# A change to a kernel

A Trainium2 kernel in raw Bass. Each change is traced through the code before it is run; then its result is given, and at the end why.

## The inputs

From the reference program:

~~~python
D_MODEL = 1024
BATCH = 1
SEQ = 256
DEPTH = 2
N_HEADS_MLA = 8
MLA_QK_NOPE = 64
MLA_QK_ROPE = 32
MLA_V = 64
MLA_Q_RANK = 768
MLA_KV_RANK = 256
MLA_QK = MLA_QK_NOPE + MLA_QK_ROPE
N_HEADS_SB = 8
SB_HEAD = 64
N_HEADS_MOBA = 8
MOBA_HEAD = 64
MOBA_BLOCK = 256
MOBA_TOPK = 3
MOBA_Q_CHUNK = 32
Q_BLOCK = 128
ROPE_THETA = 500000.0
PARTIAL_ROPE_DIM = MOBA_HEAD // 4
D_FF = 4 * D_MODEL
N_BRANCH = 3
EPS = 1e-6
NEG_INF = -1e30
W_MLA = N_HEADS_MLA * MLA_V
W_SB = N_HEADS_SB * SB_HEAD
W_MOBA = N_HEADS_MOBA * MOBA_HEAD
IN_SPLITS = (MLA_Q_RANK, MLA_KV_RANK, MLA_QK_ROPE, 3 * W_SB, 3 * W_MOBA, N_BRANCH * D_MODEL)
D_IN = sum(IN_SPLITS)
SPLIT_POINTS = [int(v) for v in np.cumsum(IN_SPLITS)[:-1]]
N_A_LAYERS = DEPTH // 2
N_B_LAYERS = DEPTH - N_A_LAYERS
N_DENSE = (DEPTH + 1) // 2
N_MOE = DEPTH // 2
ROPE_THETA_2 = 10000.0
LN_EPS = 1e-5
DN_ALPHA = (2.0 * DEPTH) ** 0.25
DN_BETA = (8.0 * DEPTH) ** -0.25
RET_HEADS = 4
RET_DK = D_MODEL // RET_HEADS
NSA_HEADS = 16
def setup_inputs(seed=0):
    out = dict(first_inputs(seed))
    for name, value in second_inputs(seed + 1).items():
        if name != "x":
            out[name + "_2"] = value
    return out
def setup_inputs(seed=0):
    import zlib
    import numpy as np
    out = dict(_drawn_inputs(seed))
    spreads = {}
    factors = {'norm1_g': 3.93,
     'q_norm_g': 8.0,
     'kv_norm_g': 8.0,
     'ret_gn_g_2': 17.796,
     'cmp_k_pe_2': 8.0,
     'cmp_k_w1_2': 2.858,
     'cmp_v_pe_2': 3.748}
    for name, (base, spread) in spreads.items():
        noise = np.random.default_rng([zlib.crc32(name.encode()), seed]).standard_normal(out[name].shape)
        drawn = base * np.exp(spread * noise) if base else spread * noise
        out[name] = __import__('jax').numpy.asarray(drawn.astype(out[name].dtype))
    for name, factor in factors.items():
        out[name] = (out[name] * factor).astype(out[name].dtype)
    return out
~~~

## The kernel

This version passes the check below. Parts that the changes do not touch are left out, as marked.

~~~python
from contextlib import ExitStack
import numpy as np
import concourse.bass as bass
from concourse import mybir
F32 = mybir.dt.float32
F32R = mybir.dt.float32r
BF16 = mybir.dt.bfloat16
I32 = mybir.dt.int32
ALU = mybir.AluOpType
ACT = mybir.ActivationFunctionType
AX = mybir.AxisListType.X
P = 128
S = 256
NT = S // P
# ... lines 15 to 22 left out
KB = D // P
HD = 64
NH = 8
Q_RANK, KV_RANK, ROPE = 768, 256, 32
MLA_QK = 96
# ... lines 28 to 37 left out
CMP_LEN, CMP_STRIDE, N_CMP, CMP_HID = 32, 16, 15, 256
# ... lines 39 to 44 left out
FIRST_MODS = 16
FIRST_LOADS = [m for n in (2, 0) for u in range(4) for m in (4 * n + u, 4 * n + 4 + u)]
def modulation_schedule():
    chunks, after, own = [(0, "b", i * 512, i * 512) for i in range(4)], [-2] * FIRST_MODS, [True] * FIRST_MODS
# ... lines 49 to 72 left out
HEAD_GROUPS = [(0, 0, NH), (1, 0, NH // 2), (1, NH // 2, NH // 2)]
# ... lines 74 to 123 left out
    def at(self, name, more=0):
        v = self.n.get(name, 0) + more
        for reg, stride in self.loops:
            if stride.get(name):
                v = reg * stride[name] + v
        return v
    def add(self, name, k=1):
        self.n[name] = self.n.get(name, 0) + k
# ... lines 132 to 169 left out
    before, loops = dict(c.n), c.loops
# ... lines 171 to 183 left out
def program(nc, a, consts, decays, out):
    ctx = ExitStack()
    with ctx:
        def sb(name, shape, dt=F32):
            return ctx.enter_context(nc.sbuf_tensor(name, shape, dt))
        def sem(name):
            return ctx.enter_context(nc.semaphore(name))
# ... lines 191 to 198 left out
        yh = sb("yh", [P, KB, S], F32R)
        yl = sb("yl", [P, KB, S], F32R)
# ... lines 201 to 205 left out
        att = sb("att", [P, 6144])
        rope_tab = sb("rope_tab", [P, NT, 2 * (16 + 8)])
        st = sb("st", [P, 160])
        nmax = sb("nmax", [P, 32])
        rsum = sb("rsum", [P, 32])
# ... lines 211 to 216 left out
        ps = ctx.enter_context(nc.psum_tensor("ps", [P, 8, 512], F32))
        with ExitStack() as attentions:
            proj = attentions.enter_context(nc.sbuf_tensor("proj", [P, NT, 2560], F32))
            qT = attentions.enter_context(nc.sbuf_tensor("qT", [P, NH, S], F32))
            kT = attentions.enter_context(nc.sbuf_tensor("kT", [P, NH, S], F32))
# ... lines 222 to 244 left out
        job_ready = sem("job_ready")
        job_act = sem("job_act")
        job_dve = sem("job_dve")
        src_ready = sem("src_ready")
        vec_ready = sem("vec_ready")
# ... lines 250 to 255 stand in the diff
        comb_ready = sem("comb_ready")
        comb_free = sem("comb_free")
        gain_a_ready, gain_b_ready = sem("gain_a_ready"), sem("gain_b_ready")
# ... lines 259 to 277 left out
        first_raw = [b.rearrange("p j n -> p (j n)")[:, i * USIZE:(i + 1) * USIZE] for b, n in ((proj[:, :, :], 5), (qT[:, :, :], 2), (kT[:, :, :], 2))
                     for i in range(n)]
        first_raw += [b[:, i * USIZE:(i + 1) * USIZE] for b, first, n in ((att, 1, 5), (mod_a, 0, 2)) for i in range(first, first + n)]
        c_rows = att[:, 0:1024].rearrange("p (k s) -> p k s", k=KB)
        sb_qkv = mod_b[:, :].rearrange("p (t n) -> p t n", t=NT)
        mb_qkv = proj[:, :, 1024:2560]
# ... lines 284 to 294 stand in the diff
        act_tmp = att[:, 0:1024].rearrange("p (t n) -> p t n", t=NT)
        hidden = att[:, 1024:2048].rearrange("p (t n) -> p t n", t=NT)
        xth = yh[:, :, :].rearrange("p k s -> p (k s)").rearrange("p (t n) -> p t n", t=NT)
        xtl = yl[:, :, :].rearrange("p k s -> p (k s)").rearrange("p (t n) -> p t n", t=NT)
        cos_mla, sin_mla = rope_tab[:, :, 0:16], rope_tab[:, :, 16:32]
        cos_mb, sin_mb = rope_tab[:, :, 32:40], rope_tab[:, :, 40:48]
        ret_S0 = att[:, 0:1024].rearrange("p (h k) -> p h k", h=RET_H)
        ret_S1 = att[:, 1024:1536].rearrange("p (h k) -> p h k", h=RET_H)
# ... lines 303 to 306 left out
        CW = NSA_G * N_CMP
# ... lines 308 to 323 left out
        CH = NH * N_CMP
# ... lines 325 to 328 left out
        NSA_GROUPS = [(s, kind, t, h0, n) for s in range(2) for kind in range(2) for t, h0, n in HEAD_GROUPS]
# ... lines 330 to 340 left out
        def bank_order(n):
            return [h for odd in range(2) for h in range(odd, n, 2)]
        def units_of(k_rows):
            return k_rows // (UROWS * P)
        def pe_program(pe, c):
            def clear(e):
                e.wait_ge(t_lo, c.at("t", 2))
                e.wait_ge(job_act, c.at("job_a", 1))
                e.wait_ge(job_dve, c.at("job_d", 1))
# ... lines 350 to 352 left out
            def source(e):
                c.add("src")
                e.wait_ge(src_ready, c.at("src"))
            def unit(e, lhs, tiles, k0, banks, width, first, last, blocks=UROWS, at=0):
# ... lines 357 to 370 left out
                mm.then_inc(unit_used, 1)
# ... lines 372 to 388 left out
            def by_tile(e, lhs, group, between={}, tell=False):
                for t in range(NT):
                    for i, (k0, banks, width, first, last, blocks, at) in enumerate(group):
# ... lines 392 to 394 left out
                        if t == 0:
                            if last and tell:
                                mm.then_inc(tile_used, 1)
                            continue
                        mm.then_inc(unit_used, 1)
# ... lines 400 to 403 left out
                def piece(e):
                    source(e)
                    for b in range(0, KB, 4):
                        bank = 6 + c.parity("t")
                        e.wait_ge(t_lo, c.at("t", 1))
                        for j in range(4):
                            tr = e.transpose(ps[:, bank, j * P:(j + 1) * P], src(t, b + j), ident)
                        tr.then_inc(t_ready, 1)
                        c.add("t")
# ... lines 413 to 449 left out
            def turned(e):
                e.wait_ge(t_lo, c.at("t", 2))
# ... lines 452 to 461 left out
            def side_turn(e, src, blocks):
                e.wait_ge(job_act, c.at("job_a", 1))
                e.wait_ge(job_dve, c.at("job_d", 1))
                turn(e, src, blocks)
            def sum_modulation(e):
                n = c.n.get("mod", 0)
                e.wait_ge(t_lo, c.at("t", 2))
                e.wait_ge(job_dve, c.at("job_d", 1))
# ... lines 470 to 473 left out
            def wide_turns(src, at, d, first, n=2):
                def piece(e):
                    for h in range(first, first + 2 * n, 2):
                        def fill(e, bank):
                            for j in range(2):
                                for t in range(NT):
                                    tr = e.transpose(ps[0:d, bank, (j * NT + t) * P:(j * NT + t + 1) * P],
                                                     src[:, t, at + (h + j) * d:at + (h + j + 1) * d], ident)
                            return tr
                        side_job(e, fill)
                return piece
            def side_scores(g, paired):
# ... lines 486 to 491 stand in the diff
                                 mask.broadcast_to([P, per, w]), start=True, stop=False)
                    for j in range(n):
                        h = h0 + j
                        if paired:
                            rows_ = slice(h % 2 * HD, h % 2 * HD + HD)
                            mm = e.matmul(ps[:, 4 + j % 2, j // 2 * w:(j // 2 + 1) * w],
                                          qT[rows_, h // 2, t * P:(t + 1) * P], kT[rows_, h // 2, 0:w],
                                          start=False, stop=j >= n - 2)
                        else:
                            mm = e.matmul(ps[:, 4 + j // per, j % per * w:(j % per + 1) * w],
                                          qT[0:MLA_QK, h, t * P:(t + 1) * P], kT[0:MLA_QK, h, 0:w],
                                          start=False, stop=j % per == per - 1)
                    mm.then_inc(score_ready, 1)
                return piece
            def side_turns(g):
                def piece(e):
                    c.add("prob")
                    e.wait_ge(prob_ready, c.at("prob"))
                    for half in range(2):
                        def fill(e, bank):
                            for j in range(4):
                                at = (half * 4 + j) * P
                                tr = e.transpose(ps[:, bank, j * P:(j + 1) * P], side_p[g % 2][:, at:at + P], ident)
                            return tr
                        side_job(e, fill)
# ... lines 517 to 538 stand in the diff
                        c.add("prob")
                        e.wait_ge(prob_ready, c.at("prob"))
                    else:
                        e.wait_ge(job_act, c.at("job_a", 1))
                        e.wait_ge(job_dve, c.at("job_d", 1))
# ... lines 544 to 548 left out
                    for h in range(NH) if g == 0 else range(4 * g - 4, 4 * g):
                        rows_ = slice(h % 2 * HD, h % 2 * HD + HD)
                        if g == 0:
                            out_ = ps[:, 4 + h % 2, h // 2 * P:(h // 2 + 1) * P]
                            mm = e.matmul(out_, kT[rows_, h // 2, P:S], qT[rows_, h // 2, P:S], start=False, stop=h > 5)
                        else:
                            out_ = ps[:, 4 + h % 2, h // 2 % 2 * S:(h // 2 % 2 + 1) * S]
                            mm = e.matmul(out_, kT[rows_, h // 2, 0:P], qT[rows_, h // 2, :], start=False, stop=h % 4 > 1)
                    mm.then_inc(score_ready, 1)
                return piece
            def stick_sums(g):
                def piece(e):
                    source(e)
                    for b in range(2):
                        mm = e.matmul(ps[:, 4 + b, :], k_("minus_from"), stick_keep[g][:, b * 512:(b + 1) * 512],
                                      start=True, stop=g == 0)
                        if g:
                            at = (4 * b + 2 * g - 2) * P
                            past = stick_keep[0][:, at:at + 2 * P].rearrange("p (h k) -> p h k", h=2)
                            mm = e.matmul(ps[:, 4 + b, :].rearrange("p (h k) -> p h k", h=2)[:, :, P:S], k_("minus"), past,
                                          start=False, stop=True)
                    mm.then_inc(score_ready, 1)
                return piece
            def stick_outputs(v):
                def piece(e):
# ... lines 574 to 586 stand in the diff
                s, kind, t, h0, n = NSA_GROUPS[i]
                bank = 2 * (i % 2)
                if i > 1:
# ... lines 590 to 595 left out
                for j in range(n):
                    place_ = j % 2 * per + j // 2
                    head = s * NH + h0 + bank_order(n)[place_]
                    rows_ = slice(head % 2 * HD, head % 2 * HD + HD)
                    at = place_ % per * P * (t + 1)
                    mm = e.matmul(ps[:, bank + j % 2, at:at + P * (t + 1)], qT[rows_, head // 2, t * P:(t + 1) * P],
                                  kT[rows_, kind * NSA_G + head // 4, 0:P * (t + 1)], start=False, stop=j >= n - 2)
                mm.then_inc(score_ready, 1)
# ... lines 604 to 612 left out
            def own_outputs(e, i):
                s, kind, t, h0, n = NSA_GROUPS[i]
                e.wait_ge(job_act, c.at("job_a", -1 if i < NSA_STEPS - 1 else 1))
                e.wait_ge(job_dve, c.at("job_d", -1 if i < NSA_STEPS - 1 else 1))
# ... lines 617 to 619 left out
                for place_, h in enumerate(bank_order(n)):
                    head = s * NH + h0 + h
                    at = (3 + 2 * kind) * 256 + head // 4 * HD
                    for b in range(t + 1):
                        w = slice((place_ * (t + 1) + b) * P, (place_ * (t + 1) + b + 1) * P)
                        mm = e.matmul(ps[:, 4 + t, (h0 + h) * HD:(h0 + h + 1) * HD], own_pT[i % 2][:, w],
                                      proj[:, b, at:at + HD], start=b == 0, stop=b == t)
                if h0 + n == NH:
                    mm.then_inc(pv_ready, 1)
            def cmp_scores(e, t):
                for pair in range(NH):
                    at = (t * NH + pair) * 2 * N_CMP
                    mm = e.matmul(ps[:, 4, at:at + 2 * N_CMP], qT[:, pair, t * P:(t + 1) * P],
                                  kc[:, pair // 2].rearrange("p o n -> p (o n)"), start=True, stop=True)
                if t == NT - 1:
                    mm.then_inc(score_ready, 1)
# ... lines 636 to 715 left out
            def turn_hidden(e, kind):
                e.wait_ge(evac_dve, c.at("chunk", 2))
                if kind is RELU2:
                    e.wait_ge(job_dve, c.at("job_d", 1))
# ... lines 720 to 767 left out
            def layer(e, l):
                base = c.n.get("unit", 0)
                lat, X, Y = proj[:, :, 0:1056], (xh, xl, P), (yh, yl, P)
                def at(w, *pieces):
                    c.weave.setdefault(base + SIDE + w, []).extend(pieces)
                def lat_turns(first):
                    def piece(e):
                        if first == 0:
                            source(e)
                        side_turn(e, lambda t, b: lat[:, t, (first + b) * P:(first + b + 1) * P], 4)
# ... lines 778 to 785 left out
                    def piece(e):
                        source(e)
                        side_turn(e, lambda t, b: work[:, t, (4 * half + b) * P:(4 * half + b + 1) * P], 4)
# ... lines 789 to 795 left out
                at(3, sum_modulation)
# ... lines 797 to 799 left out
                at(14, stick_scores(2))
                at(15, keys_ready, wide_turns(k_cat, 0, MLA_QK, 0))
                at(17, stick_sums(2), wide_turns(k_cat, 0, MLA_QK, 4))
# ... lines 803 to 824 stand in the diff
                    at(ATT_UNITS - SIDE + 8 * n + 16, sum_modulation)
                first_chunk(e, lambda t, b: work[:, t, b * P:(b + 1) * P], X, 352)
                for _ in range(2):
# ... lines 828 to 833 left out
                chunk(e, Y, NT, KV_RANK, k0=6)
                chunk(e, Y, NT, KV_RANK, k0=6)
# ... lines 836 to 842 stand in the diff
                        for _ in range(2):
                            chunk(e, X, NT, D)
# ... lines 845 to 859 left out
            def retention(e):
# ... lines 861 to 863 left out
                def at(i, *pieces):
                    c.weave.setdefault(i, []).extend(pieces)
# ... lines 866 to 873 left out
                def scores(e):
# ... lines 875 to 879 left out
                    for h in range(RET_H):
                        for b in range(2):
                            mm = e.matmul(ps[:, 7, h * P:(h + 1) * P], kT[:, 2 * h + b, P:S],
                                          qT[:, 2 * h + b, P:S], start=b == 0, stop=b == 1)
                    mm.then_inc(score_ready, 1)
# ... lines 885 to 936 left out
                def at(i, *pieces):
                    c.weave.setdefault(base + i, []).extend(pieces)
# ... lines 939 to 1066 left out
                        def piece(e):
                            if t == 0:
                                c.add("out")
                                e.wait_ge(out_lo, c.at("out"))
                            e.wait_ge(comb_free, c.at("comb", 1))
                            w = slice(n * 512, (n + 1) * 512)
                            e.matmul(ps[:, 4 + t, :], onehotT[b][:, t * P:(t + 1) * P], eh[:, w], start=True, stop=False)
                            e.matmul(ps[:, 4 + t, :], onehotT[b][:, t * P:(t + 1) * P], el[:, w], start=False,
                                     stop=True).then_inc(comb_ready, 1)
                            c.add("comb")
# ... lines 1077 to 1149 left out
        def act_program(act, c):
# ... lines 1151 to 1197 left out
            def turn(e, hi, blocks, tiles=NT, by_tile=()):
                if by_tile:
                    for t, b in ((t, b) for t in by_tile for b in range(0, blocks, 4)):
# ... lines 1201 to 1203 left out
                        e.activation(hi[:, b:b + 4, t * P:(t + 1) * P], ps[:, bank, :].rearrange("p (b s) -> p b s", b=4),
                                     ACT.Copy).then_inc(t_hi, 1)
                    return
                for b in range(0, blocks, 2):
# ... lines 1208 to 1210 left out
                    e.activation(hi[:, b:b + 2, :].rearrange("p b s -> p (b s)"), ps[:, bank, 0:2 * tiles * P],
                                 ACT.Copy).then_inc(t_hi, 1)
            def jobs(e, copies):
                for copy in copies:
                    side = c.parity("job")
                    c.add("job")
                    if side == 0:
                        e.wait_ge(job_ready, c.at("job"))
                        copy(e, 6).then_inc(job_act, 1)
# ... lines 1220 to 1227 left out
            def root_of_squares(e, sources):
# ... lines 1229 to 1235 left out
                for i in range(0, len(sources), NT):
                    r = e.activation(st[:, 8 + i:8 + i + NT], st[:, i:i + NT], ACT.Sqrt, bias=k_("eps"),
                                     scale=1.0 / sources[i].shape[-1])
# ... lines 1239 to 1241 left out
            def half_square(e, t, n):
                e.drain()
                e.activation(att[:, 5120:5632], x[:, t, n * 512:(n + 1) * 512], ACT.Square,
                             accum_out=st[:, 2 * n + t:2 * n + t + 1])
# ... lines 1246 to 1248 left out
            def tile_root(e, t):
# ... lines 1250 to 1252 left out
                e.activation(st[:, 8 + t:9 + t], st[:, 2 + t:3 + t], ACT.Sqrt, bias=st[:, 26 + t:27 + t],
                             scale=1.0 / D).then_inc(act_ready, 1)
# ... lines 1255 to 1279 left out
                        nothing_to_read(e)
                        turn(e, xh, KB, by_tile=(0,))
            def wide_copies(dst, d, first):
# ... lines 1283 to 1299 stand in the diff
                                          for half in range(2)])
            def stick_soft(g):
                def piece(e):
                    soft = stick_p[g]
                    c.add("score")
                    e.wait_ge(score_ready, c.at("score"))
                    e.activation(soft, scores_at, ACT.Abs)
                    e.drain().then_inc(act_ready, 1)
                    e.activation(soft, soft, ACT.Exp, scale=-1.0)
                    e.drain()
                    e.activation(soft, soft, ACT.Ln, bias=1.0).then_inc(act_ready, 1)
                return piece
            def stick_exponential(g):
                def piece(e):
                    c.add("score")
                    vec(e)
                    e.activation(stick_p[g], stick_lb, ACT.Exp).then_inc(prob_ready, 1)
# ... lines 1317 to 1322 left out
            def own_attention(e):
                c.add("score")
                def exponentials(i):
                    s, kind, t, h0, n = NSA_GROUPS[i]
# ... lines 1327 to 1329 left out
                    for place_, h in enumerate(bank_order(n)):
                        span = slice(place_ * w, (place_ + 1) * w)
                        ex = e.activation(own_p[i % 2][:, span], sc[:, span], ACT.Exp, scale=0.125,
                                          bias=nmax[:, at + place_:at + place_ + 1], accum_out=rsum[:, at + h:at + h + 1])
                    ex.then_inc(own_prob, 1)
# ... lines 1335 to 1380 left out
            def layer(e, l):
                base = c.n.get("unit", 0)
                def at(w, *pieces):
                    c.weave.setdefault(base + SIDE + w, []).extend(pieces)
                def lat_squares(first, width, at_):
                    def piece(e):
                        if at_ == 0:
                            vec(e)
                        for t in range(NT):
                            e.drain()
                            e.activation(att[:, 5120:5120 + width], proj[:, t, first:first + width], ACT.Square,
                                         accum_out=st[:, at_ + t:at_ + t + 1])
# ... lines 1393 to 1397 left out
                def turned(first, blocks=4):
                    return lambda e: turn(e, yh[:, first:first + blocks, :], blocks)
                def keys(t):
                    def piece(e):
                        if t == 0:
                            e.drain()
                            e.wait_ge(evac_dve, c.at("chunk", 2))
                        dst = k_cat[:, t, :].rearrange("p (h d) -> p h d", h=NH)[:, :, 0:HD]
                        src = proj[:, t, 0:1024].rearrange("p (h d) -> p h d", h=NH)[:, :, 0:HD]
                        e.activation(dst, src, ACT.Copy).then_inc(key_ready, 1)
                    return piece
                mla = float(1.0 / np.sqrt(MLA_QK))
# ... lines 1410 to 1422 left out
                at(16, wide_copies(kT, MLA_QK, 0))
                at(18, wide_copies(kT, MLA_QK, 4))
# ... lines 1425 to 1442 stand in the diff
                    side_chunk(e, D, copy_to(proj[:, 0, i * 352:(i + 1) * 352]), {} if i else {0: [turn_second]})
                for i in range(3):
# ... lines 1445 to 1447 left out
                for i in range(2):
                    side_chunk(e, KV_RANK, copy_to(proj[:, 0, i * 512:(i + 1) * 512]))
# ... lines 1450 to 1462 left out
                def at(i, *pieces):
                    c.weave.setdefault(i, []).extend(pieces)
                def wide_copy(dst, b):
                    return lambda e: jobs(e, [plain(dst[:, b:b + 2, :], lambda bank: ps[:, bank, :].rearrange("p (h s) -> p h s", h=2))])
                def turned(first):
                    return lambda e: turn(e, yh[:, first:first + 4, :], 4)
# ... lines 1469 to 1489 left out
            def sparse_attention(e):
                base = c.n.get("unit", 0)
                def at(i, *pieces):
                    c.weave.setdefault(base + i, []).extend(pieces)
                def twice_values(e):
                    e.drain()
                    e.wait_ge(evac_dve, c.at("chunk", 2))
                    for t in range(NT):
                        src = proj[:, t, 256:512].rearrange("p (g r d) -> p g r d", g=NSA_G, r=1)
                        e.activation(work[:, t, 512:1024].rearrange("p (g r d) -> p g r d", g=NSA_G, r=2),
                                     src.broadcast_to([P, NSA_G, 2, HD]), ACT.Copy).then_inc(key_ready, 1)
                def rounded(w):
                    def piece(e):
                        vec(e)
                        e.activation(flat_h[w], flat[w], ACT.Copy).then_inc(act_ready, 1)
                    return piece
                def gelu(w):
                    def piece(e):
                        e.wait_ge(unit_used, c.at("unit", RING - 1))
                        e.activation(cmp_hid[w], ps[0:CW, 4 + w, 0:CMP_HID], ACT.Gelu_apprx_tanh).then_inc(hid_ready, 1)
# ... lines 1510 to 1515 left out
                def router_rounded(e):
                    e.wait_ge(extra_small, 80)
                    e.activation(router_h, router, ACT.Copy).then_inc(act_ready, 1)
# ... lines 1519 to 1648 left out
        def dve_program(dve, c):
# ... lines 1650 to 1658 left out
            def add_modulation(e, m):
# ... lines 1660 to 1667 left out
                for j in range(UROWS):
# ... lines 1669 to 1673 left out
                    else:
                        e.drain()
                        last = e.scalar_tensor_tensor(total, w[:, j, :], c_col[:, k:k + 1], total, ALU.mult, ALU.add)
# ... lines 1677 to 1717 left out
            def turn(e, hi, lo, blocks, tiles=NT, by_tile=()):
# ... lines 1719 to 1727 left out
                for b in range(0, blocks, 2):
# ... lines 1729 to 1731 left out
                    e.tensor_tensor(lo[:, b:b + 2, :].rearrange("p b s -> p (b s)"), ps[:, bank, 0:2 * tiles * P],
                                    hi[:, b:b + 2, :].rearrange("p b s -> p (b s)").bitcast(F32),
                                    ALU.subtract).then_inc(t_lo, 1)
            def jobs(e, copies):
                for copy in copies:
# ... lines 1737 to 1740 left out
                    if side == 1:
                        e.wait_ge(job_ready, c.at("job"))
                        copy(e, 7).then_inc(job_dve, 1)
# ... lines 1744 to 1750 left out
            def to_pe(e):
                e.drain().then_inc(src_ready, 1)
# ... lines 1753 to 1799 left out
            def over_heads(v, heads, n):
                return v.rearrange("p (h o) -> p h o", o=1).broadcast_to([P, heads, n])
            def row_over_heads(v, heads):
                return v.rearrange("p (o n) -> p o n", o=1).broadcast_to([P, heads, v.shape[-1]])
            def wide_copies(dst, d, first):
                return lambda e: jobs(e, [plain(dst[0:d, h:h + 2, :],
                                                lambda bank: ps[0:d, bank, :].rearrange("p (h s) -> p h s", h=2))
                                          for h in range(first, first + 4, 2)])
            def side_greatest(g, scale):
                t, h0, n = HEAD_GROUPS[g]
                def piece(e):
                    c.add("score")
                    e.wait_ge(score_ready, c.at("score"))
                    top = nmax[:, t * NH + h0:t * NH + h0 + n]
                    e.tensor_reduce(top, scores_at.rearrange("p (h k) -> p h k", h=n), AX, ALU.max)
                    e.drain()
                    e.tensor_scalar(top, top, -scale, None, ALU.mult)
                    to_act(e)
                return piece
# ... lines 1819 to 1834 stand in the diff
                                                           scale, None, ALU.mult)
                return lambda e: jobs(e, [copy(h) for h in range(0, 4, 2)])
            def stick_copy(g):
                def piece(e):
                    c.add("score")
                    e.wait_ge(score_ready, c.at("score"))
                    from_act(e)
                    e.tensor_copy(stick_lb, scores_at)
                return piece
            def stick_logs(g):
                def piece(e):
                    e.drain()
                    from_act(e)
                    e.scalar_tensor_tensor(stick_keep[g], stick_lb, 0.0, stick_p[g], ALU.max, ALU.add)
                    to_pe(e)
                return piece
            def stick_add(g):
                def piece(e):
                    c.add("score")
                    e.wait_ge(score_ready, c.at("score"))
# ... lines 1855 to 1865 stand in the diff
                for t in range(tiles):
                    other = act_tmp[:, t, :] if kind is RELU2 else ps[:, 1, :]
# ... lines 1868 to 1879 left out
            def mlp(e, hid, width, kind, end):
                steps, pair = width // kind[0], kind[2]
# ... lines 1882 to 1896 left out
            def layer(e, l):
                base = c.n.get("unit", 0)
                def at(w, *pieces):
                    c.weave.setdefault(base + SIDE + w, []).extend(pieces)
# ... lines 1901 to 1917 left out
                    def piece(e):
                        rope_heads(e, proj[:, t, 1024:1056].rearrange("p (h d) -> p h d", h=1), 1, 16,
                                   cos_mla[:, t, :], sin_mla[:, t, :], 4608)
                        kt = k_cat[:, t, :].rearrange("p (h d) -> p h d", h=NH)
                        e.tensor_copy(kt[:, :, HD:MLA_QK], row_over_heads(proj[:, t, 1024:1056], NH))
# ... lines 1923 to 1944 left out
                def values_used(e):
                    e.sem_inc(bias_used[3], 1)
                def turned(first, blocks=4):
                    return lambda e: turn(e, yh[:, first:first + blocks, :], yl[:, first:first + blocks, :], blocks)
                mla = float(1.0 / np.sqrt(MLA_QK))
# ... lines 1950 to 1964 left out
                at(0, wide_copies(kT, P, 0))
                at(2, stick_copy(0), stick_logs(0))
                at(4, take_modulation)
# ... lines 1968 to 1970 left out
                at(13, query_rope)
                at(15, stick_copy(2), stick_logs(2))
# ... lines 1973 to 1996 stand in the diff
                at(56, gates_used)
                at(58, turned(0))
                for n in range(6 if l + 1 < DEPTH else 2):
                    at(ATT_UNITS - SIDE + 8 * n + 17, take_modulation)
# ... lines 2001 to 2186 left out
                    def piece(e):
                        if t == 0 and h == 0:
                            chunks_read_by_act(e)
                        at = base + h * RET_DK
                        rope_heads(e, proj[:, t, at:at + RET_DK].rearrange("p (h d) -> p h d", h=1), 1, P,
                                   k_("ret_cos")[:, t * P:(t + 1) * P], k_("ret_sin")[:, t * P:(t + 1) * P], 0)
# ... lines 2193 to 2197 left out
                def at(i, *pieces):
                    c.weave.setdefault(i, []).extend(pieces)
# ... lines 2200 to 2203 left out
                def turned(first):
                    return lambda e: turn(e, yh[:, first:first + 4, :], yl[:, first:first + 4, :], 4)
# ... lines 2206 to 2232 left out
                    def piece(e):
                        chunks_read_by_act(e)
                        for t in range(NT):
                            i = h * NT + t
                            e.scalar_tensor_tensor(view(t, h), view(t, h), st[:, 16 + i:17 + i], ret_V[:, t, h * 512:(h + 1) * 512],
                                                   ALU.mult, ALU.mult)
                        if h:
                            to_pe(e)
# ... lines 2241 to 2285 left out
                def at(i, *pieces):
                    c.weave.setdefault(base + i, []).extend(pieces)
# ... lines 2288 to 2302 left out
                    def piece(e):
                        for t in range(NT):
                            src = proj[:, t, first:first + 256].rearrange("p (g r d) -> p g r d", g=NSA_G, r=1)
                            e.tensor_copy(dst[:, t, 0:512].rearrange("p (g r d) -> p g r d", g=NSA_G, r=2),
                                          src.broadcast_to([P, NSA_G, 2, HD]))
                        to_pe(e)
# ... lines 2309 to 2327 left out
                    def piece(e):
                        from_act(e)
                        e.tensor_tensor(flat_l[w], flat[w], flat_h[w].bitcast(F32), ALU.subtract)
                        to_pe(e)
# ... lines 2332 to 2544 left out
                        def piece(e):
                            c.add("comb")
                            e.wait_ge(comb_ready, c.at("comb"))
                            w = slice(n * 512, (n + 1) * 512)
                            e.scalar_tensor_tensor(x[:, t, w], ps[:, 4 + t, :], now[b][:, 4 + t:5 + t], x[:, t, w],
                                                   ALU.mult, ALU.add).then_inc(comb_free, 1)
# ... lines 2551 to 2627 left out
            def first_sums(e, m, half):
                total = mod_sum[:, half, :]
                e.wait_ge(first_ready[m], 16)
                for j in range(UROWS):
# ... lines 2632 to 2634 left out
                    else:
                        e.drain()
                        last = e.scalar_tensor_tensor(total, w, c_col[:, k:k + 1], total, ALU.mult, ALU.add)
# ... lines 2638 to 2969 left out
~~~

## The check

Each version is built for the chip and then run in the instruction-level simulator with its race detector on. The run must end, and the outputs must be finite and agree with the reference within bounds. A version can fail by a data race, a semaphore race, a deadlock, NaN or inf, wrong values, a read of memory that it has not written, or a refusal by the build. The simulator fills memory that was never written with NaN and refuses most reads of bytes that still belong to an earlier tile.

## Change 1, to the kernel above

~~~diff
--- before.py
+++ after.py
@@ -250,6 +250,8 @@
         act_ready = sem("act_ready")
         score_ready = sem("score_ready")
         prob_ready = sem("prob_ready")
+        exp_ready = sem("exp_ready")
+        head_hi, head_lo = sem("head_hi"), sem("head_lo")
         pv_ready = sem("pv_ready")
         pv_read = sem("pv_read")
         own_prob = sem("own_prob")
@@ -284,11 +286,10 @@
         gates = mod_b[:, 0:2 * D].rearrange("p (t n) -> p t n", t=NT)
         side_p = [att[:, i * 1024:(i + 1) * 1024] for i in range(2)]
         side_pT = [att[:, 3072 + g * 1024:4096 + g * 1024] for g in range(3)]
-        side_out = att[:, 0:1024].rearrange("p (t n) -> p t n", t=NT)
         stick_p = [att[:, g * 1024:(g + 1) * 1024] for g in range(3)]
         stick_lb = att[:, 3072:4096]
         stick_keep = [att[:, 4096:5120], att[:, 5120:6144], att[:, 5120:6144]]
-        stick_out = att[:, 3072:4096].rearrange("p (t n) -> p t n", t=NT)
+        heads_at = ps[:, 4:6, :].rearrange("p b n -> p (b n)").rearrange("p (k s) -> p k s", k=4)
         scores_at = ps[:, 4:6, :].rearrange("p b n -> p (b n)")
         q_up = mod_a[:, 0:1536].rearrange("p (t n) -> p t n", t=NT)
         k_cat = work[:, :, 0:768]
@@ -486,6 +487,9 @@
                 t, h0, n = HEAD_GROUPS[g]
                 per, w = 512 // (P * (t + 1)), P * (t + 1)
                 def piece(e):
+                    if g:
+                        c.add("exp")
+                        e.wait_ge(exp_ready, c.at("exp"))
                     mask = causal16[:, (1 - t) * P:2 * P].rearrange("p (o k) -> p o k", o=1)
                     for b in range(2):
                         e.matmul(ps[:, 4 + b, :].rearrange("p (h k) -> p h k", h=per), ident16[:, :],
@@ -517,22 +521,26 @@
                 return piece
             def side_outputs(v, paired):
                 def piece(e):
+                    c.add("exp")
+                    e.wait_ge(exp_ready, c.at("exp"))
                     e.wait_ge(job_act, c.at("job_a", 1))
                     e.wait_ge(job_dve, c.at("job_d", 1))
                     for g, (t, h0, n) in enumerate(HEAD_GROUPS):
-                        for place_, j in enumerate(bank_order(n) if paired else range(n)):
-                            h = h0 + j
+                        places = bank_order(n) if paired else list(range(n))
+                        for pair in range(n // 2):
                             for b in range(t + 1):
-                                at = (place_ * (t + 1) + b) * P
-                                mm = e.matmul(ps[:, 4 + t, h * HD:(h + 1) * HD], side_pT[g][:, at:at + P], v(b, h),
-                                              start=b == 0, stop=b == t)
+                                for odd in range(2):
+                                    h = h0 + 2 * pair + odd
+                                    at = (places.index(h - h0) * (t + 1) + b) * P
+                                    mm = e.matmul(head_out(h)[:, t * P:(t + 1) * P], v(b, h), side_pT[g][:, at:at + P],
+                                                  start=g == 0 and h % 4 < 2, stop=g > 0 and b == 1 and h % 4 > 1)
                     mm.then_inc(pv_ready, 1)
                 return piece
-            def side_heads(heads):
-                def piece(e):
-                    source(e)
-                    side_turn(e, lambda t, b: heads[:, t, b * P:(b + 1) * P], 4)
-                return piece
+            def head_out(h):
+                return ps[h % 2 * HD:h % 2 * HD + HD, 4 + h // 4, h // 2 % 2 * S:(h // 2 % 2 + 1) * S]
+            def heads_made(e):
+                c.add("head")
+                e.wait_ge(head_lo, c.at("head"))
             def stick_scores(g):
                 def piece(e):
                     if g:
@@ -574,13 +582,11 @@
                     c.add("prob")
                     e.wait_ge(prob_ready, c.at("prob"))
                     for h in range(NH):
+                        at1 = (h % 4 % 2 * 2 + h % 4 // 2) * S
+                        e.matmul(head_out(h), v(0, h), stick_p[1 + h // 4][:, at1:at1 + S], start=h % 4 < 2, stop=False)
+                    for h in range(NH):
                         at0 = (h % 2 * 4 + h // 2) * P
-                        at1 = (h % 4 % 2 * 2 + h % 4 // 2) * S
-                        own = stick_p[1 + h // 4][:, at1:at1 + S]
-                        w = slice(h * HD, (h + 1) * HD)
-                        e.matmul(ps[:, 4, w], own[:, 0:P], v(0, h), start=True, stop=True)
-                        e.matmul(ps[:, 5, w], own[:, P:S], v(0, h), start=True, stop=False)
-                        mm = e.matmul(ps[:, 5, w], stick_p[0][:, at0:at0 + P], v(1, h), start=False, stop=True)
+                        mm = e.matmul(head_out(h)[:, P:S], v(1, h), stick_p[0][:, at0:at0 + P], start=False, stop=h % 4 > 1)
                     mm.then_inc(pv_ready, 1)
                 return piece
             def own_scores(e, i):
@@ -803,22 +809,27 @@
                 at(19, wide_turns(q_up, 0, MLA_QK, 0))
                 at(20, stick_outputs(lambda t, h: sb_qkv[:, t, 1024 + h * HD:1024 + (h + 1) * HD]))
                 at(21, wide_turns(q_up, 0, MLA_QK, 4))
-                at(23, source, side_heads(stick_out), side_scores(0, False))
+                at(23, heads_made, side_scores(0, False))
                 at(24, sum_modulation)
-                at(26, side_turns(0), side_scores(1, False))
-                at(27, sum_modulation)
-                at(29, side_turns(1), side_scores(2, False))
-                at(30, wide_turns(mb_qkv, 512, P, 0))
-                at(32, side_turns(2))
-                at(34, side_outputs(lambda t, h: proj[:, t, h * P + HD:(h + 1) * P], False))
-                at(35, wide_turns(mb_qkv, 0, P, 0))
-                at(37, side_heads(side_out), side_scores(0, True))
-                at(40, side_turns(0), side_scores(1, True))
-                at(41, sum_modulation)
-                at(43, side_turns(1), side_scores(2, True))
-                at(46, side_turns(2))
-                at(48, side_outputs(lambda t, h: mb_qkv[:, t, 1024 + h * HD:1024 + (h + 1) * HD], True), sum_modulation)
-                at(50, side_heads(side_out))
+                at(26, side_scores(1, False))
+                at(27, side_turns(0))
+                at(28, sum_modulation)
+                at(29, side_scores(2, False))
+                at(30, side_turns(1))
+                at(31, wide_turns(mb_qkv, 512, P, 0))
+                at(33, side_turns(2))
+                at(35, side_outputs(lambda t, h: proj[:, t, h * P + HD:(h + 1) * P], False))
+                at(36, wide_turns(mb_qkv, 0, P, 0))
+                at(37, heads_made, side_scores(0, True))
+                at(40, side_scores(1, True))
+                at(41, side_turns(0))
+                at(42, sum_modulation)
+                at(43, side_scores(2, True))
+                at(44, side_turns(1))
+                at(47, side_turns(2))
+                at(48, sum_modulation)
+                at(49, side_outputs(lambda t, h: mb_qkv[:, t, 1024 + h * HD:1024 + (h + 1) * HD], True))
+                at(51, heads_made)
                 at(54, merged_turns(0))
                 at(57, merged_turns(1))
                 for n in range(6 if l + 1 < DEPTH else 2):
@@ -836,7 +847,6 @@
                 for _ in range(5):
                     chunk(e, X, NT, D)
                 for branch in (1, 0, 2):
-                    turned(e)
                     for _ in range(2):
                         chunk(e, Y, NT, 512, k0=0 if branch else 4)
                     if branch < 2:
@@ -1283,17 +1293,24 @@
                 return lambda e: jobs(e, [plain(dst[0:d, h:h + 2, :],
                                                 lambda bank: ps[0:d, bank, :].rearrange("p (h s) -> p h s", h=2))
                                           for h in range(first, first + 4, 2)])
-            def side_exponentials(g, scale, paired):
+            def side_exponentials(g, scale):
                 t, h0, n = HEAD_GROUPS[g]
                 w = P * (t + 1)
                 def piece(e):
                     c.add("score")
                     vec(e)
-                    for place_, j in enumerate(bank_order(n) if paired else range(n)):
+                    for place_ in range(n):
                         at, span = t * NH + h0, slice(place_ * w, (place_ + 1) * w)
                         ex = e.activation(side_p[g % 2][:, span], scores_at[:, span], ACT.Exp, scale=scale,
-                                          bias=nmax[:, at + place_:at + place_ + 1], accum_out=rsum[:, at + j:at + j + 1])
-                    ex.then_inc(prob_ready, 1)
+                                          bias=nmax[:, at + place_:at + place_ + 1],
+                                          accum_out=rsum[:, at + place_:at + place_ + 1])
+                    ex.then_inc(exp_ready, 1)
+                return piece
+            def heads_rounded(first):
+                def piece(e):
+                    c.add("pv")
+                    e.wait_ge(pv_ready, c.at("pv"))
+                    e.activation(yh[:, first:first + 4, :], heads_at, ACT.Copy).then_inc(head_hi, 1)
                 return piece
             def side_copies(g):
                 return lambda e: jobs(e, [plain(side_pT[g][:, half * 512:(half + 1) * 512], lambda bank: ps[:, bank, :])
@@ -1425,18 +1442,19 @@
                 at(19, stick_exponential(2))
                 at(20, wide_copies(qT, MLA_QK, 0))
                 at(22, wide_copies(qT, MLA_QK, 4))
-                at(24, turned(0))
-                at(25, side_exponentials(0, mla, False))
-                at(27, side_copies(0), side_exponentials(1, mla, False))
-                at(30, side_copies(1), side_exponentials(2, mla, False))
-                at(31, wide_copies(kT, P, 0))
-                at(33, side_copies(2))
-                at(36, wide_copies(qT, P, 0))
-                at(38, turned(4), side_exponentials(0, 0.125, True))
-                at(41, side_copies(0), side_exponentials(1, 0.125, True))
-                at(44, side_copies(1), side_exponentials(2, 0.125, True))
-                at(47, side_copies(2))
-                at(51, turned(0))
+                at(21, heads_rounded(0))
+                at(25, side_exponentials(0, mla))
+                at(28, side_copies(0), side_exponentials(1, mla))
+                at(31, side_copies(1), side_exponentials(2, mla))
+                at(32, wide_copies(kT, P, 0))
+                at(34, side_copies(2))
+                at(36, heads_rounded(4))
+                at(37, wide_copies(qT, P, 0))
+                at(39, side_exponentials(0, 0.125))
+                at(42, side_copies(0), side_exponentials(1, 0.125))
+                at(45, side_copies(1), side_exponentials(2, 0.125))
+                at(48, side_copies(2))
+                at(50, heads_rounded(0))
                 at(55, turned(4))
                 at(58, turned(0))
                 for i in range(3):
@@ -1819,16 +1837,25 @@
             def side_copies(g):
                 return lambda e: jobs(e, [plain(side_pT[g][:, half * 512:(half + 1) * 512], lambda bank: ps[:, bank, :])
                                           for half in range(2)])
-            def side_output(e):
-                c.add("pv")
-                e.wait_ge(pv_ready, c.at("pv"))
-                e.reciprocal(rsum[:, 0:2 * NH], rsum[:, 0:2 * NH])
-                e.drain()
-                for t in range(NT):
-                    e.tensor_tensor(side_out[:, t, :].rearrange("p (h d) -> p h d", h=NH),
-                                    ps[:, 4 + t, :].rearrange("p (h d) -> p h d", h=NH),
-                                    over_heads(rsum[:, t * NH:(t + 1) * NH], NH, HD), ALU.mult)
-                to_pe(e)
+            def side_scaled(g):
+                t, h0, n = HEAD_GROUPS[g]
+                w = P * (t + 1)
+                def piece(e):
+                    c.add("exp")
+                    e.wait_ge(exp_ready, c.at("exp"))
+                    r = rsum[:, t * NH + h0:t * NH + h0 + n]
+                    e.reciprocal(r, r)
+                    e.drain()
+                    p = side_p[g % 2].rearrange("p (h k) -> p h k", h=n)
+                    e.tensor_tensor(p, p, over_heads(r, n, w), ALU.mult).then_inc(prob_ready, 1)
+                return piece
+            def heads_remainder(first):
+                def piece(e):
+                    c.add("head")
+                    e.wait_ge(head_hi, c.at("head"))
+                    e.tensor_tensor(yl[:, first:first + 4, :], heads_at, yh[:, first:first + 4, :].bitcast(F32),
+                                    ALU.subtract).then_inc(head_lo, 1)
+                return piece
             def scaled_copies(dst, scale):
                 def copy(h):
                     return lambda e, bank: e.tensor_scalar(dst[:, h:h + 2, :], ps[:, bank, :].rearrange("p (h s) -> p h s", h=2),
@@ -1855,11 +1882,6 @@
                     e.tensor_tensor(stick_lb, stick_lb, scores_at, ALU.add)
                     to_act(e)
                 return piece
-            def stick_output(e):
-                c.add("pv")
-                e.wait_ge(pv_ready, c.at("pv"))
-                e.tensor_copy(stick_out, ps[:, 4:6, :])
-                to_pe(e)
             def make_hidden(e, kind, bank=0):
                 wide, tiles = kind[0], kind[3]
                 e.wait_ge(evac_act, c.at("chunk", 2))
@@ -1973,24 +1995,31 @@
                 at(16, wide_copies(kT, MLA_QK, 0))
                 at(18, stick_add(2), wide_copies(kT, MLA_QK, 4), key_rope)
                 at(20, wide_copies(qT, MLA_QK, 0))
-                at(21, stick_output, values_used)
+                at(21, heads_remainder(0), values_used)
                 at(22, wide_copies(qT, MLA_QK, 4), queries_used)
-                at(24, turned(0), side_greatest(0, mla))
+                at(24, side_greatest(0, mla))
                 at(25, take_modulation)
-                at(27, side_copies(0), side_greatest(1, mla))
-                at(28, take_modulation)
-                at(30, side_copies(1), side_greatest(2, mla))
-                at(31, wide_copies(kT, P, 0))
-                at(33, side_copies(2))
-                at(35, side_output)
-                at(36, wide_copies(qT, P, 0))
-                at(38, turned(4), side_greatest(0, 0.125))
-                at(41, side_copies(0), side_greatest(1, 0.125))
-                at(42, take_modulation)
-                at(44, side_copies(1), side_greatest(2, 0.125))
-                at(47, side_copies(2))
-                at(49, side_output, take_modulation)
-                at(51, turned(0))
+                at(26, side_scaled(0))
+                at(27, side_greatest(1, mla))
+                at(28, side_copies(0))
+                at(29, take_modulation, side_scaled(1))
+                at(30, side_greatest(2, mla))
+                at(31, side_copies(1))
+                at(32, wide_copies(kT, P, 0), side_scaled(2))
+                at(34, side_copies(2))
+                at(36, heads_remainder(4))
+                at(37, wide_copies(qT, P, 0))
+                at(38, side_greatest(0, 0.125))
+                at(40, side_scaled(0))
+                at(41, side_greatest(1, 0.125))
+                at(42, side_copies(0))
+                at(43, take_modulation, side_scaled(1))
+                at(44, side_greatest(2, 0.125))
+                at(45, side_copies(1))
+                at(46, side_scaled(2))
+                at(48, side_copies(2))
+                at(49, take_modulation)
+                at(50, heads_remainder(0))
                 at(53, lambda e: scale_gain(e, mod_a))
                 at(54, merged)
                 at(55, turned(4))
~~~

### Trace

1. Hunks in order.
 - Semaphores `exp_ready`, `head_hi`, `head_lo` are added.
 - The `side_out` and `stick_out` views go; `heads_at` views PSUM banks 4-5 as [P,4,256].
 - PE `side_scores` waits `exp_ready` when g>0.
 - PE `side_outputs` now writes transposed heads into `head_out(h)`. `side_heads` is replaced by `heads_made`, which waits `head_lo`.
 - PE `stick_outputs` writes the same transposed layout.
 - The PE weave from 23 to 51 is rescheduled.
 - `turned(e)` goes from the branch loop.
 - ACT: `rsum` is indexed by place, exponentials increment `exp_ready`, and `heads_rounded` writes `yh`.
 - The ACT weave is rescheduled.
 - DVE: `side_scaled` replaces `side_output`, and `heads_remainder` writes `yl`.
 - DVE `stick_output` goes, and the DVE weave is rescheduled.

2. Layout of `head_out(h)`. h=0 gives partitions 0-63, bank 4, columns 0-255. h=3 gives partitions 64-127, bank 4, columns 256-511. h=7 gives partitions 64-127, bank 5, columns 256-511. In `heads_at`, k=h//2, so feature 64h+d lands in block h//2 at partition (h%2)*64+d. That is the layout the `Y` chunks need. `v(b,h)` [128,64] as stationary and 128 columns of `side_pT` as moving give [64,128], which fits.

3. Do the accumulate flags lose a partial sum? In `side_outputs`, g=0 starts at h=0,1,4,5: one start for each half of the partitions in each bank. The Trainium skill's PSUM page says a start clears bits over a bank and the quadrants written. h=2 then finds clear bits and overwrites, as does t=1 at b=0; b=1 adds. In `stick_outputs`, the first loop writes all 256 columns of each head and the second adds to columns 128-255. No start follows another group's writes in the same bank and quadrants. The sums hold.

4. Normalisation. `side_greatest` puts maxima in place order. `accum_out` now uses `at + place_`, and `side_scaled` multiplies `side_p[g%2]`, viewed with h=n, by `over_heads(r, n, w)`. For g=2, r is `rsum[:, 12:16]`, with n=4 and w=256, so n*w=1024. The order agrees for paired heads as well.

5. `exp_ready` counts. ACT adds three per attention. DVE adds one in each `side_scaled`. PE adds in `side_scores(1)`, `side_scores(2)` and `side_outputs`, also three. `score_ready` for g=1 follows PE's wait on exp 1, so banks 4-5 are not rewritten under ACT's read; DVE's maxima precede through `vec(e)`. Buffer reuse: `side_p[0]` for g=2 is rewritten after `side_scores(2)` at 29, which follows `side_turns(0)` at 27 on PE, whose matmuls complete in order. Closed.

6. Does the new schedule deadlock? PE 23, DVE 24, ACT 25, DVE 26, PE 27 forms a forward chain. PE 26 needs only ACT 25. DVE 32 runs `wide_copies` and then `side_scaled(2)`, before PE 33. Job order is turns 0, turns 1, wide, turns 2, wide on all three engines. No cycle appears in the printed pieces.

7. What went with the removed blocks? `side_heads` called `side_turn`, whose first lines are `e.wait_ge(job_act, c.at("job_a", 1))` and `e.wait_ge(job_dve, c.at("job_d", 1))`. It stood directly before `side_scores(0, ...)` in the old pieces at 23 and 37. Its replacement is only:
 `c.add("head")`, `e.wait_ge(head_lo, c.at("head"))`.
 Question: did the lost waits order the `qT` copies before the score matmuls?

8. Follow 23. PE at 21 runs `wide_turns(q_up, 0, MLA_QK, 4)`: two jobs, transposing heads 4-5 and 6-7 into the job banks. ACT at 22 and DVE at 22 run `wide_copies(qT, MLA_QK, 4)`, which write `qT[0:96, 4:8, :]`. PE at 23 runs `heads_made`, then `side_scores(0, False)`, reading `qT[0:MLA_QK, h, 0:P]` for h=0..7. `head_lo` is incremented by `heads_remainder(0)` at DVE 21, earlier on that queue than the copy at 22. It depends on `heads_rounded(0)` at ACT 21, again earlier than ACT's copy at 22. So `head_lo` says nothing about those copies.

9. Could `side_scores` carry the wait itself? The piece opens with `if g:`, which is false for g=0, then the mask matmuls, then the matmuls on `qT`. The body has no `job_act` or `job_dve` wait. The next such wait printed is in `sum_modulation` at 24, after the reads.

10. Follow 37. PE at 36 runs `wide_turns(mb_qkv, 0, P, 0)`; ACT and DVE at 37 write `qT[:, 0:4, :]` (DVE through its 37 piece). PE at 37 waits the second `head_lo`, made by `heads_remainder(4)` at DVE 36, before that DVE copy. ACT's `heads_rounded(4)` at 36 likewise precedes its copy. `side_scores(0, True)` reads `qT[rows_, h // 2, 0:P]`, all four blocks being copied. The gap is the same. The `kT` copies at 32 are safe: `side_outputs` at 35 waits both job semaphores.

11. Might the ordinary weight units between the pieces order it? Their bodies are partly left out. A bank-free wait concerns an earlier chunk's evacuation, and no printed one follows the job copies. Engines run independently, so being one weave slot later orders nothing.

12. `pv_ready`. DVE loses three `c.add("pv")` per layer and ACT gains three. `own_outputs` still increments `pv_ready`. If DVE is its later reader, that wait is three low per layer; the reading lines are left out, so this stays a suspicion. Likewise PE drops four `source` calls against three printed `to_pe` removals; the partner of the extra `source` at 23 is not visible.

13. `yh`/`yl` reuse: `heads_rounded(0)` at 50 waits for `side_outputs` at 49 on PE. The removed `turned(e)` is replaced by `heads_made` for the data; exact unit positions of the branches are left out.

14. Weighing. The new PSUM arithmetic, scaling and `exp_ready` chain hold. The removed `side_turn` took the only visible ordering between the last `qT` copies and `side_scores(0, ...)`, at both 23 and 37. It is a read on PE against writes on ACT and DVE with no semaphore between. The race detector should report it at 23, before any numerical effect or the suspected `pv` miscount is judged. The forecast is a data race on `qT`.

Verdict before the run: it fails with a data race (chance of passing: 6 in 100).

### Result

The version failed with a data race.

~~~text
RaceCondition: Single-core race (core 0)
READ(qT) without proper synchronization with prior op WRITE(qT) which is Activation instruction #103, but this READ is only synchronized with Activation instructions through #101.
Prior Instruction I-14497 : ACT Activation wait:S[job_ready]>=11 out=[dt.float32@qT_set+1024:[[2048, 96], [1, 512]]] in=[dt.float32@ps_set+3072:[[4096, 96], [1, 512]], 0, 1, 0] func=ActivationFunctionType.Copy  update:S[job_act]++1
Current Instruction I-3140 :  PE Matmult out=[dt.float32@ps_set+2560:[[4096, 128], [1, 128]]] in=[dt.float32@kT_set+1024:[[2048, 96], [1, 128]], dt.float32@qT_set+1024:[[2048, 96], [1, 128]]] start_tensor_calc=False stop_tensor_calc=False tile_size=(128, 128) tile_position=(0, 0) 
~~~

## Trying a fix

Steps 7 to 9 found it: Activation #103 is a `qT` copy; `side_scores(0, False)` reads it, ordered only through #101. For `g == 0`, restore both job waits, covering step 10. Step 12's imbalances are mended too: `source` at 23, likely paired with `key_rope`, and DVE's `pv` counts.

~~~diff
--- before.py
+++ after.py
@@ -491,4 +491,7 @@
                         c.add("exp")
                         e.wait_ge(exp_ready, c.at("exp"))
+                    else:
+                        e.wait_ge(job_act, c.at("job_a", 1))
+                        e.wait_ge(job_dve, c.at("job_d", 1))
                     mask = causal16[:, (1 - t) * P:2 * P].rearrange("p (o k) -> p o k", o=1)
                     for b in range(2):
@@ -810,5 +813,5 @@
                 at(20, stick_outputs(lambda t, h: sb_qkv[:, t, 1024 + h * HD:1024 + (h + 1) * HD]))
                 at(21, wide_turns(q_up, 0, MLA_QK, 4))
-                at(23, heads_made, side_scores(0, False))
+                at(23, source, heads_made, side_scores(0, False))
                 at(24, sum_modulation)
                 at(26, side_scores(1, False))
@@ -1853,4 +1856,5 @@
                 def piece(e):
                     c.add("head")
+                    c.add("pv")
                     e.wait_ge(head_hi, c.at("head"))
                     e.tensor_tensor(yl[:, first:first + 4, :], heads_at, yh[:, first:first + 4, :].bitcast(F32),
~~~

The restored waits cover every job copy before either first score matmul, and their producers at 22 and 37 need nothing from that piece. Four `source` removals against three `to_pe` removals become three against three, and DVE again counts three `pv` per layer. Remaining risks are a hidden ACT reader of `pv_ready` and an earlier reuse of `yh` or `yl` against left-out chunks. A pass is more likely than not. Chance of passing: 72 in 100.

The patched version passed the check.

The run confirms that the patched version is free of the reported race; it was not run on a chip. The patch cures the fault. The restored waits stand before the mask matmuls, which do not read `qT`; only the matmuls on `qT` and `kT` need them. Pairing `source` with `key_rope`, and a later `pv` reader on DVE, were guesses at left-out lines; neither hunk was tested alone.

## Why change 1 failed

The rule that decides is in the Trainium skill's architecture page: engines synchronise only through semaphores, and unsynchronised access to the same memory is a real hazard. A semaphore raised earlier on a queue says nothing of a later write there. Before the change, `side_turn`'s two job waits protected both first score pieces. A chip would be exposed too: PE could read stale `qT`.

The trace in hindsight. The forecast was right. Steps 7 to 9 decided it. The message confirms the ACT half; the DVE half, heads 6 and 7, and step 10's case at 37 are likely, not shown by a failing run.

Step 12 rested on left-out readers. Its count of three `pv` per layer is right, and the patched version adds `c.add("pv")` in `heads_remainder` and puts one `source` back at 23, which matches the four dropped against three `to_pe` calls. Passing does not show that either was needed. Steps 11 and 13 also rested on left-out lines.

To carry over. When a helper that waits before its own work is replaced, list what those waits also ordered for the later pieces on that engine, and check that some remaining wait still covers those writes. A new semaphore covers them only if it is raised after them, not earlier on the same queue.
